# Re-spacing the background gate scatters over the blocks, and a longer, uneven lag between the two matmul stages of the dense expert block

A Trainium2 kernel in raw Bass, reviewed for correctness before it was run.

## The reference

~~~python
import math
import jax, jax.numpy as jnp
from jax import lax
import numpy as np
D_MODEL = 1024
BATCH = 1
SEQ = 1024
DEPTH = 1
DEC_BATCH = 1
DEC_SEQ = 32
PAST_LEN = 256
CHUNK = 64
Q_BLOCK = 128
SB_HEADS = 8
SB_HEAD_DIM = 64
SB_WIDTH = SB_HEADS * SB_HEAD_DIM
MLA_HEADS = 8
MLA_NOPE_DIM = 64
MLA_ROPE_DIM = 32
MLA_V_DIM = 64
MLA_Q_LORA = 384
MLA_KV_LORA = 256
MLA_WIDTH = MLA_HEADS * MLA_V_DIM
ROPE_THETA = 10000.0
PEER_HEADS = 8
PEER_N_KEYS = 128
PEER_N_EXPERTS = PEER_N_KEYS * PEER_N_KEYS
PEER_TOPK = 16
PEER_KEY_DIM = 256
PEER_HALF = PEER_KEY_DIM // 2
PEER_BLOCK = 128
ALPHA = (2.0 * DEPTH) ** 0.25
BETA = (8.0 * DEPTH) ** -0.25
EPS = 1e-5
NEG_INF = -1e30
IN_SIZES = (SB_WIDTH, SB_WIDTH, SB_WIDTH, MLA_Q_LORA, MLA_KV_LORA, MLA_ROPE_DIM, D_MODEL, D_MODEL)
IN_SPLITS = tuple(int(s) for s in np.cumsum(IN_SIZES)[:-1])
IN_WIDTH = int(sum(IN_SIZES))
kernel_name = "hybrid_stickbreak_mla_peer_stream_step"
def layer_norm(x, g, b):
    xf = x.astype(jnp.float32)
    mu = jnp.mean(xf, axis=-1, keepdims=True)
    var = jnp.mean(jnp.square(xf - mu), axis=-1, keepdims=True)
    return ((xf - mu) * lax.rsqrt(var + EPS) * g.astype(jnp.float32) + b.astype(jnp.float32)).astype(x.dtype)
def rms_norm(x, g):
    xf = x.astype(jnp.float32)
    ms = jnp.mean(jnp.square(xf), axis=-1, keepdims=True)
    return (xf * lax.rsqrt(ms + EPS) * g.astype(jnp.float32)).astype(x.dtype)
def rope(x, pos):
    half = x.shape[-1] // 2
    inv = ROPE_THETA ** (-jnp.arange(half, dtype=jnp.float32) / half)
    ang = pos.astype(jnp.float32)[:, None] * inv[None, :]
    shape = (ang.shape[0],) + (1,) * (x.ndim - 3) + (half,)
    cos = jnp.cos(ang).reshape(shape).astype(x.dtype)
    sin = jnp.sin(ang).reshape(shape).astype(x.dtype)
    x1, x2 = x[..., :half], x[..., half:]
    return jnp.concatenate([x1 * cos - x2 * sin, x1 * sin + x2 * cos], axis=-1)
def sweep_queries(attend, q_arrays, q_pos):
    tq = q_pos.shape[0]
    if tq <= Q_BLOCK or tq % Q_BLOCK != 0:
        return attend(*q_arrays, q_pos)
    nb = tq // Q_BLOCK
    def split(a):
        return jnp.swapaxes(a.reshape((a.shape[0], nb, Q_BLOCK) + a.shape[2:]), 0, 1)
    blocks = tuple(split(a) for a in q_arrays) + (q_pos.reshape(nb, Q_BLOCK),)
    out = lax.map(lambda args: attend(*args), blocks)
    out = jnp.swapaxes(out, 0, 1)
    return out.reshape((out.shape[0], tq) + out.shape[3:])
def stick_breaking_attend(q, k, v, q_pos, k_pos):
    z = jnp.einsum('bqhd,bkhd->bhqk', q, k, preferred_element_type=jnp.float32) * (SB_HEAD_DIM ** -0.5)
    causal = k_pos[None, :] < q_pos[:, None]
    log_beta = jax.nn.log_sigmoid(z)
    log_one_minus = jnp.where(causal, jax.nn.log_sigmoid(-z), 0.0)
    suffix = lax.cumsum(log_one_minus, axis=3, reverse=True) - log_one_minus
    a = jnp.where(causal, jnp.exp(log_beta + suffix), 0.0)
    return jnp.einsum('bhqk,bkhd->bqhd', a.astype(v.dtype), v)
def mla_attend(q_nope, q_pe, k_nope, k_pe, v, q_pos, k_pos):
    s = (jnp.einsum('bqhd,bkhd->bhqk', q_nope, k_nope, preferred_element_type=jnp.float32)
         + jnp.einsum('bqhr,bkr->bhqk', q_pe, k_pe, preferred_element_type=jnp.float32))
    s = s * ((MLA_NOPE_DIM + MLA_ROPE_DIM) ** -0.5)
    mask = (k_pos // CHUNK)[None, :] <= (q_pos // CHUNK)[:, None]
    p = jax.nn.softmax(jnp.where(mask, s, NEG_INF), axis=-1)
    return jnp.einsum('bhqk,bkhd->bqhd', p.astype(v.dtype), v)
def peer(h, peer_wq, peer_sub_keys, peer_u, peer_v):
    n = h.shape[0]
    nb = -(-n // PEER_BLOCK)
    hp = jnp.pad(h, ((0, nb * PEER_BLOCK - n), (0, 0))).reshape(nb, PEER_BLOCK, D_MODEL)
    def block(xb):
        q = (xb @ peer_wq).reshape(PEER_BLOCK, PEER_HEADS, 2, PEER_HALF)
        s = jnp.einsum('thcd,hckd->thck', q, peer_sub_keys, preferred_element_type=jnp.float32)
        s1, i1 = lax.top_k(s[:, :, 0], PEER_TOPK)
        s2, i2 = lax.top_k(s[:, :, 1], PEER_TOPK)
        cand_s = (s1[..., :, None] + s2[..., None, :]).reshape(PEER_BLOCK, PEER_HEADS, PEER_TOPK * PEER_TOPK)
        cand_i = (i1[..., :, None] * PEER_N_KEYS + i2[..., None, :]).reshape(PEER_BLOCK, PEER_HEADS, PEER_TOPK * PEER_TOPK)
        top_s, top_pos = lax.top_k(cand_s, PEER_TOPK)
        experts = jnp.take_along_axis(cand_i, top_pos, axis=-1)
        g = jax.nn.softmax(top_s, axis=-1).astype(xb.dtype)
        u = peer_u[experts]
        act = jax.nn.gelu(jnp.einsum('thkd,td->thk', u, xb), approximate=False)
        v = peer_v[experts]
        return jnp.einsum('thk,thkd->td', g * act, v)
    out = lax.map(block, hp).reshape(nb * PEER_BLOCK, D_MODEL)
    return out[:n]
def layer(x, q_pos, past, w_in, q_norm_g, w_uq, kv_norm_g, w_uk, w_uv, w_oa, w_ob, w_out,
          ln1_g, ln1_b, peer_wq, peer_sub_keys, peer_u, peer_v, ln2_g, ln2_b):
    b, t, _ = x.shape
    proj = x @ w_in
    sb_q, sb_k, sb_v, c_q, c_kv, k_r, g_a, g_b = jnp.split(proj, IN_SPLITS, axis=-1)
    sb_q = sb_q.reshape(b, t, SB_HEADS, SB_HEAD_DIM)
    sb_k = sb_k.reshape(b, t, SB_HEADS, SB_HEAD_DIM)
    sb_v = sb_v.reshape(b, t, SB_HEADS, SB_HEAD_DIM)
    q = (rms_norm(c_q, q_norm_g) @ w_uq).reshape(b, t, MLA_HEADS, MLA_NOPE_DIM + MLA_ROPE_DIM)
    q_nope = q[..., :MLA_NOPE_DIM]
    q_pe = rope(q[..., MLA_NOPE_DIM:], q_pos)
    ckv = rms_norm(c_kv, kv_norm_g)
    kpe = rope(k_r, q_pos)
    new_state = (sb_k, sb_v, ckv, kpe)
    if past is None:
        k_sb, v_sb, ckv_all, kpe_all = new_state
        k_pos = q_pos
    else:
        p_k, p_v, p_ckv, p_kpe = past
        k_sb = jnp.concatenate([p_k, sb_k], axis=1)
        v_sb = jnp.concatenate([p_v, sb_v], axis=1)
        ckv_all = jnp.concatenate([p_ckv, ckv], axis=1)
        kpe_all = jnp.concatenate([p_kpe, kpe], axis=1)
        k_pos = jnp.concatenate([jnp.arange(p_k.shape[1], dtype=jnp.int32), q_pos])
    tk = ckv_all.shape[1]
    k_nope = (ckv_all @ w_uk).reshape(b, tk, MLA_HEADS, MLA_NOPE_DIM)
    v_mla = (ckv_all @ w_uv).reshape(b, tk, MLA_HEADS, MLA_V_DIM)
    o_a = sweep_queries(lambda qb, pb: stick_breaking_attend(qb, k_sb, v_sb, pb, k_pos), (sb_q,), q_pos)
    o_b = sweep_queries(lambda qn, qe, pb: mla_attend(qn, qe, k_nope, kpe_all, v_mla, pb, k_pos),
                        (q_nope, q_pe), q_pos)
    merged = (jax.nn.sigmoid(g_a) * (o_a.reshape(b, t, SB_WIDTH) @ w_oa)
              + jax.nn.sigmoid(g_b) * (o_b.reshape(b, t, MLA_WIDTH) @ w_ob))
    h = layer_norm(ALPHA * x + merged @ w_out, ln1_g, ln1_b)
    ff = peer(h.reshape(b * t, D_MODEL), peer_wq, peer_sub_keys, peer_u, peer_v).reshape(b, t, D_MODEL)
    y = layer_norm(ALPHA * h + ff, ln2_g, ln2_b)
    return y, new_state
def setup_inputs(seed: int = 0) -> dict:
    key = jax.random.key(seed)
    ks = jax.random.split(key, 24)
    nrm = jax.random.normal
    f32 = jnp.float32
    w_in = jnp.concatenate([
        nrm(ks[0], (DEPTH, D_MODEL, 2 * SB_WIDTH), f32) * D_MODEL ** -0.5,
        nrm(ks[1], (DEPTH, D_MODEL, SB_WIDTH), f32) * (D_MODEL ** -0.5 * BETA),
        nrm(ks[2], (DEPTH, D_MODEL, IN_WIDTH - 3 * SB_WIDTH), f32) * D_MODEL ** -0.5,
    ], axis=-1)
    return {
        "x_prompt": nrm(ks[3], (BATCH, SEQ, D_MODEL), f32),
        "x_sample": nrm(ks[4], (DEC_BATCH, DEC_SEQ, D_MODEL), f32),
        "cache_sb_k": nrm(ks[5], (DEPTH, DEC_BATCH, PAST_LEN, SB_HEADS, SB_HEAD_DIM), f32),
        "cache_sb_v": nrm(ks[6], (DEPTH, DEC_BATCH, PAST_LEN, SB_HEADS, SB_HEAD_DIM), f32) * BETA,
        "cache_mla_ckv": nrm(ks[7], (DEPTH, DEC_BATCH, PAST_LEN, MLA_KV_LORA), f32),
        "cache_mla_kpe": nrm(ks[8], (DEPTH, DEC_BATCH, PAST_LEN, MLA_ROPE_DIM), f32),
        "w_in": w_in,
        "q_norm_g": 1.0 + 0.01 * nrm(ks[9], (DEPTH, MLA_Q_LORA), f32),
        "w_uq": nrm(ks[10], (DEPTH, MLA_Q_LORA, MLA_HEADS * (MLA_NOPE_DIM + MLA_ROPE_DIM)), f32) * MLA_Q_LORA ** -0.5,
        "kv_norm_g": 1.0 + 0.01 * nrm(ks[11], (DEPTH, MLA_KV_LORA), f32),
        "w_uk": nrm(ks[12], (DEPTH, MLA_KV_LORA, MLA_HEADS * MLA_NOPE_DIM), f32) * MLA_KV_LORA ** -0.5,
        "w_uv": nrm(ks[13], (DEPTH, MLA_KV_LORA, MLA_HEADS * MLA_V_DIM), f32) * (MLA_KV_LORA ** -0.5 * BETA),
        "w_oa": nrm(ks[14], (DEPTH, SB_WIDTH, D_MODEL), f32) * (SB_WIDTH ** -0.5 * BETA),
        "w_ob": nrm(ks[15], (DEPTH, MLA_WIDTH, D_MODEL), f32) * (MLA_WIDTH ** -0.5 * BETA),
        "w_out": nrm(ks[16], (DEPTH, D_MODEL, D_MODEL), f32) * (D_MODEL ** -0.5 * BETA),
        "ln1_g": 1.0 + 0.01 * nrm(ks[17], (DEPTH, D_MODEL), f32),
        "ln1_b": 0.01 * nrm(ks[18], (DEPTH, D_MODEL), f32),
        "peer_wq": nrm(ks[19], (DEPTH, D_MODEL, PEER_HEADS * PEER_KEY_DIM), f32) * D_MODEL ** -0.5,
        "peer_sub_keys": nrm(ks[20], (DEPTH, PEER_HEADS, 2, PEER_N_KEYS, PEER_HALF), f32) * PEER_HALF ** -0.5,
        "peer_u": nrm(ks[21], (DEPTH, PEER_N_EXPERTS, D_MODEL), f32) * D_MODEL ** -0.5,
        "peer_v": nrm(ks[22], (DEPTH, PEER_N_EXPERTS, D_MODEL), f32) * BETA,
        "ln2_g": 1.0 + 0.01 * nrm(ks[23], (DEPTH, D_MODEL), f32),
        "ln2_b": 0.01 * nrm(jax.random.fold_in(ks[23], 1), (DEPTH, D_MODEL), f32),
    }
def reference(x_prompt, x_sample, cache_sb_k, cache_sb_v, cache_mla_ckv, cache_mla_kpe,
              w_in, q_norm_g, w_uq, kv_norm_g, w_uk, w_uv, w_oa, w_ob, w_out, ln1_g, ln1_b,
              peer_wq, peer_sub_keys, peer_u, peer_v, ln2_g, ln2_b):
    past_len = cache_sb_k.shape[2]
    pos_prompt = jnp.arange(x_prompt.shape[1], dtype=jnp.int32)
    pos_sample = past_len + jnp.arange(x_sample.shape[1], dtype=jnp.int32)
    y_p, y_s = x_prompt, x_sample
    states_p, states_s = [], []
    for l in range(DEPTH):
        w = (w_in[l], q_norm_g[l], w_uq[l], kv_norm_g[l], w_uk[l], w_uv[l], w_oa[l], w_ob[l], w_out[l],
             ln1_g[l], ln1_b[l], peer_wq[l], peer_sub_keys[l], peer_u[l], peer_v[l], ln2_g[l], ln2_b[l])
        y_p, st_p = layer(y_p, pos_prompt, None, *w)
        past = (cache_sb_k[l], cache_sb_v[l], cache_mla_ckv[l], cache_mla_kpe[l])
        y_s, st_s = layer(y_s, pos_sample, past, *w)
        states_p.append(st_p)
        states_s.append(st_s)
    sb_k_p = jnp.stack([s[0] for s in states_p])
    sb_v_p = jnp.stack([s[1] for s in states_p])
    ckv_p = jnp.stack([s[2] for s in states_p])
    kpe_p = jnp.stack([s[3] for s in states_p])
    sb_k_s = jnp.stack([s[0] for s in states_s])
    sb_v_s = jnp.stack([s[1] for s in states_s])
    ckv_s = jnp.stack([s[2] for s in states_s])
    kpe_s = jnp.stack([s[3] for s in states_s])
    return (y_p, y_s, sb_k_p, sb_v_p, ckv_p, kpe_p, sb_k_s, sb_v_s, ckv_s, kpe_s)
_drawn_inputs = setup_inputs
def setup_inputs(seed=0):
    import zlib
    import numpy as np
    out = dict(_drawn_inputs(seed))
    spreads = {}
    factors = {'cache_sb_k': 4.814,
     'cache_sb_v': 2.985,
     'cache_mla_kpe': 2.955,
     'q_norm_g': 8.0,
     'kv_norm_g': 5.64,
     'ln2_g': 5.734,
     'ln2_b': 5.545}
    for name, (base, spread) in spreads.items():
        noise = np.random.default_rng([zlib.crc32(name.encode()), seed]).standard_normal(out[name].shape)
        drawn = base * np.exp(spread * noise) if base else spread * noise
        out[name] = __import__('jax').numpy.asarray(drawn.astype(out[name].dtype))
    for name, factor in factors.items():
        out[name] = (out[name] * factor).astype(out[name].dtype)
    return out
~~~

## The kernel before

This version passed the check below.

Parts that the change does not touch are left out, as marked.

~~~python
from contextlib import ExitStack
import concourse.bass as bass
from concourse import mybir
F32 = mybir.dt.float32
BF16 = mybir.dt.bfloat16
U32 = mybir.dt.uint32
ALU = mybir.AluOpType
ACT = mybir.ActivationFunctionType
AX = mybir.AxisListType.X
P = 128
D = 1024
KC = D // P
SEQ, NEW, PAST = 1024, 32, 256
TOKENS = SEQ + NEW
TILES = SEQ // P
SAMPLE = TILES
HEADS, HD = 8, 64
SBW = HEADS * HD
QL, KVL, RD = 384, 256, 32
QC, VC = QL // P, KVL // P
MD = HD + RD
CHUNK = 64
PKEYS, TOPK, EXPERTS = 128, 16, 128 * 128
ET = EXPERTS // P
ALPHA = 2.0 ** 0.25
EPS = 1e-5
MLA_SCALE = float(MD) ** -0.5
FAR = -1.0e30
LOWEST = -3.0e38
WIDE, FIRST = 8, 0xF8
GROUPS = ((0, 1, SAMPLE), (2, 3, 4), (5, 6, 7))
DENSE_TILES = (1, 2, 3)
DENSE = len(DENSE_TILES)
GATHERED = (0, SAMPLE, 4, 5, 6, 7)
EXP_LN = "natural_log_exp_and_others"
FG = 108512
SCORE_STAGES = 6
def rows_of(tile):
    return P if tile < TILES else NEW
class Memory:
    BASE = 16512
# ... lines 42 to 63 left out
def sems(nc, stack, *names, ids=None):
    return [stack.enter_context(nc.semaphore(n, num=None if ids is None else next(ids))) for n in names]
def banks(nc, stack, name, n):
    return [stack.enter_context(nc.psum_tensor(f"{name}{i}", [P, 512], F32)) for i in range(n)]
def hybrid_stream_step(nc, a):
    mem = Memory(nc)
    a["mla_keys"] = nc.dram_tensor("mla_keys", (MD, HEADS, SEQ), F32).ap()
    a["mla_values"] = nc.dram_tensor("mla_values", (SEQ, SBW), F32).ap()
    a["h_rows"] = nc.dram_tensor("h_rows", (TOKENS, D), F32).ap()
    a["peer_scores"] = nc.dram_tensor("peer_scores", ((TILES + 1) * HEADS, P, 2 * PKEYS), F32).ap()
    a["dense_hT"] = nc.dram_tensor("dense_hT", (P, KC, P * DENSE), F32).ap()
    a["sample_sums"] = nc.dram_tensor("sample_sums", (P, D), F32).ap()
# ... lines 76 to 89 left out
    with ExitStack() as s:
# ... lines 91 to 103 left out
        for g in groups:
            f = spaces[g.n]
            project(nc, mem, a, m, f, g, bg, groups[:g.n])
            stick_attend(nc, mem, a, m, f, g, bg, groups[:g.n + 1])
            mla_project(nc, mem, a, m, f, g, bg)
            mla_attend(nc, mem, a, m, f, g, bg)
            merge_norm(nc, mem, a, m, f, g, bg)
            score_experts(nc, mem, a, m, f, g, bg, list(zip(groups, spaces))[g.n + 1:g.n + 2])
        dense_experts(nc, mem, a, m, bg)
def foreground(mem, g):
# ... lines 114 to 129 left out
    f["w_out"] = at(f"w_out{n}", FG + 36864, [P, KC, D])
    f["ln1_g"] = at(f"ln1_g{n}", FG + 69632, [P, D])
    f["ln1_b"] = at(f"ln1_b{n}", FG + 73728, [P, D])
    f["hT"] = at(f"hT{n}", FG + 86016, [P, KC, W])
    f["xT"] = at(f"xT{n}", FG + 38912, [P, KC, W])
    f["w_in"] = [at(f"w_in_block{2 * n + i}", FG + 51200 + 16384 * i, [P, KC, 512]) for i in range(2)]
    f["w_o"] = [at(f"w_o{5 * n + i}", FG + x, [P, 2, 4, P]) for i, x in enumerate((99712, 104416 - FG, 0, 4096, 8192))]
    f["gates"] = [at(f"gates{4 * n + i}", FG + x, [P, 2, W]) for i, x in enumerate((82432, 77824, 12288, 15360))]
    halves = ((77824, 81920), (99712, 104416 - FG), (0, 4096), (8192, 12288))
    f["wq"] = [[at(f"wq_half{8 * n + 2 * i + c}", FG + x, [P, KC // 2, 2 * PKEYS]) for c, x in enumerate(xs)] for i, xs in enumerate(halves)]
    f["sub"] = at(f"sub_keysT_first{n}", FG + 98304, [P, 2, PKEYS])
    f["subs"] = at(f"sub_keysT_all{n}", FG + 31744, [P, HEADS - 1, 2, PKEYS])
    return f
class Experts:
    RING, LAG = 9, 4
    NORM_AFTER = 10
    IDS = 176
    SLOTS, FLATS = 22, 8
    STAGE_OPS = (2, 4, 2, 4, 1, 2, 1, 3, 2, 1, 1, 1)
    SOFTMAX_AFTER, INDEX_AFTER = 6, 11
    SHARES = (
        ((1, "project"), 42, 1, 9, 10), ((1, "stick"), 18, 2, 5, 38), ((1, "mla_project"), 6, 1, 1, 16), ((1, "mla"), 18, 1, 4, 34),
        ((1, "merge"), 17, 1, 2, 26), ((1, "scores"), 27, 1, 3, 12),
        ((2, "project"), 40, 1, 9, 44), ((2, "stick"), 26, 2, 6, 72), ((2, "mla_project"), 7, 1, 2, 26), ((2, "mla"), 25, 1, 5, 70),
        ((2, "merge"), 20, 1, 2, 48), ((2, "scores"), 29, 1, 0, 40),
        ((3, "dense"), 1000, 1, 24, 16),
    )
    def __init__(self, nc, mem, stack, a, m):
        self.nc, self.a, self.m = nc, a, m
        self.ring = mem.at("expert_rows", 4064, [P, self.RING, 2 * D])
        self.h = [mem.at(f"h_tile{i}", 77792 + 4096 * i, [P, D]) for i in range(2)]
        self.acc = [mem.at(f"ff_sum{i}", 85984 + 4096 * i, [P, D]) for i in range(2)]
        self.sc = [mem.at(f"expert_scores{i}", 94176 + 1024 * i, [P, 2, PKEYS]) for i in range(2)]
        at = lambda name, offset, shape, dtype=F32: mem.at(name, 96224 + offset, shape, dtype)
        self.best = at("best", 0, [P, 2, TOPK])
        self.besti = at("best_index", 128, [P, 2, TOPK], U32)
        self.pos = at("pair_position", 384, [P, TOPK], U32)
        self.keyed = at("keyed_index", 448, [P, 2, TOPK + 1], U32)
        self.pick = at("picked", 704, [P, 2, TOPK], U32)
        self.expert = at("expert_f", 832, [P, TOPK])
        self.top = at("top_scores", 896, [P, TOPK])
        self.exps = at("top_exps", 960, [P, TOPK])
        self.left = at("scores_left", 1024, [P, 2, PKEYS])
        self.cand = at("pair_scores", 2048, [P, WIDE * TOPK + TOPK - WIDE])
        self.cand2 = at("pair_scores_left", 3072, [P, WIDE * TOPK + TOPK - WIDE])
        self.apart = at("key_distances", 1536, [P, 2, TOPK, TOPK + 1], U32)
        small = lambda name, k, dtype=F32: mem.at(name, 100320 + 64 * k, [P, TOPK], dtype)
        self.index = [small(f"picked_index{i}", i, U32) for i in range(self.SLOTS)]
        self.gate = [small(f"expert_gate{i}", 22 + i) for i in range(self.SLOTS)]
# ... lines 179 to 189 left out
        self.shift = mem.at("minus_log_sum", 3488, [P, 1])
        (self.fine, self.soft, self.shared, self.indexed, self.dotted, self.gelud, self.weighed, self.used, self.sum_set,
         self.step, self.log_done, self.rstd_done, self.bias_done, self.scaled, self.gained, self.y_done) = sems(
            nc, stack, "route_step", "softmax_step", "gates_ready", "index_ready", "dotted", "gelu_done", "coef_done", "place_used", "ff_sum_set",
# ... lines 194 to 202 left out
    def lay_out(self):
        self.units = [(n, t, h) for n, t in enumerate(GATHERED) for h in (range(HEADS) if t != SAMPLE else (0, 4))]
        self.n_rows = TOPK * len(self.units)
        self.tile_first = {n: min(u for u, x in enumerate(self.units) if x[0] == n) * TOPK for n in range(len(GATHERED))}
        self.tile_last = {n: max(u for u, x in enumerate(self.units) if x[0] == n) * TOPK + TOPK - 1 for n in range(len(GATHERED))}
        self.normed = [n for n, t in enumerate(GATHERED) if t != SAMPLE]
        self.places, self.place_of, self.gains_at = [], {}, {}
# ... lines 210 to 219 left out
        for p, (kind, _) in enumerate(self.places):
            total[p % self.RING] += 16 if kind == "row" else 32
            self.landed.append(total[p % self.RING])
        self.n_steps = self.n_rows + self.LAG + self.NORM_AFTER + 3
        self.norm_at = {self.tile_last[n] + self.LAG: n for n in self.normed}
        freed = {}
        for p, (kind, x) in enumerate(self.places):
            step = x + self.LAG if kind == "row" else self.tile_last[x] + self.LAG + self.NORM_AFTER + 1
            freed.setdefault(step, []).append(p + self.RING)
        self.fetch_at = {step: [p for p in ps if p < len(self.places)] for step, ps in freed.items()}
        heads = lambda *tiles: [(t, h) for h in range(HEADS) for t in tiles]
        ahead = lambda first, *others: [(first, 0)] + [
            x for h in range(HEADS) for x in ([(first, h + 1)] if h + 1 < HEADS else []) + [(t, h) for t in others]]
        self.routes = [*ahead(0, 1), *heads(SAMPLE), *ahead(4, 2, 3), *heads(5), *heads(6), *heads(7)]
        self.N_STAGES = len(self.STAGE_OPS)
        count, self.count = 0, {}
# ... lines 236 to 240 left out
        self.dense_routes = [r for r, (t, h) in enumerate(self.routes) if t in DENSE_TILES]
        self.beside, row, quantum = {}, 0, 0
        for block, rows, batch, heads, _ in self.SHARES:
            rows = min(rows, self.n_steps - row)
            quanta = min(heads * self.N_STAGES, len(self.routes) * self.N_STAGES - quantum)
            self.beside[block] = []
            end, routed = row + rows, quantum + quanta
            while row < end or quantum < routed:
                m = min(batch, end - row)
                due = self.routed_before(row + m - 1) if row < end else 0
                if row == end or quantum < due or (routed - quantum) * rows > (end - row) * quanta:
                    assert quantum < routed, (block, row, quantum, due)
                    self.beside[block].append(("route", *divmod(quantum, self.N_STAGES)))
                    quantum += 1
                else:
                    self.beside[block].append(("rows", row, m))
                    row += m
        assert row == self.n_steps and quantum == len(self.routes) * self.N_STAGES, (row, self.n_steps, quantum)
        self.lay_out_loads()
    def lay_out_loads(self):
        home = {t: n for n, tiles in enumerate(GROUPS) for t in tiles}
        points = [(block, i, e) for block, *_ in self.SHARES for i, e in enumerate(self.beside[block])]
        opened = {g: next(k for k, (block, _, _) in enumerate(points) if block[0] > g) for g in range(len(GROUPS))}
        k_of = {e: k for k, (_, _, e) in enumerate(points) if e[0] == "route"}
        k_of |= {("row", s): k for k, (_, _, e) in enumerate(points) if e[0] == "rows" for s in range(e[1], e[1] + e[2])}
        key = lambda k: (points[k][0], points[k][1])
        self.scores_at, self.h_at, self.scatter_at = {}, {}, {}
        for r, (t, h) in enumerate(self.routes):
            k = max(k_of["route", r - 1, 0] if r >= 2 else 0, opened[home[t]])
            assert k <= k_of["route", r, 0], (r, t, h)
            self.scores_at.setdefault(key(k), []).append(r)
        for n, t in enumerate(GATHERED):
            k = max(k_of["row", self.tile_first[n - 1] + 8] if n >= 2 else 0, opened[home[t]])
            assert n == 0 or k < k_of["row", self.tile_first[n]], (n, t)
            self.h_at.setdefault(key(k), []).append(n)
        waiting, credit = [], 0.0
        share = {block: gates / min(len(self.beside[block]), 90) for block, _, _, _, gates in self.SHARES}
        for k, (block, i, e) in enumerate(points):
            credit += share[block]
            while waiting and credit >= 1:
                credit -= 1
                self.scatter_at.setdefault(key(k), []).append(waiting.pop(0))
            credit = min(credit, 4.0)
            if e[0] == "route" and e[1] in self.dense_routes and e[2] == self.N_STAGES - 1:
                waiting += [(e[1], c) for c in range(TOPK)]
        assert not waiting
    def routed_before(self, row):
        u = min(row + self.RING - self.LAG + 5, self.n_rows - 1) // TOPK
        return (self.route_of_unit[u] + 1) * self.N_STAGES
    def stage_ids(self, block):
        return range(self.IDS + 40 * (block % 2), self.IDS + 40 * (block % 2) + 40)
    def clear_last(self, pool):
        if self.blocks >= 2:
            pool.sem_clear(self.stage_ids(self.blocks))
    def begin(self, g, stage):
        self.ids = iter(self.stage_ids(self.blocks))
        self.blocks += 1
        self.block = (g, stage)
        self.events = self.beside.get(self.block, [])
        self.at, self.last_part = {"DVE": 0, "ACT": 0}, 0
        self.table = None
    def upto(self, engine, part):
        start, end = self.at[engine], int(len(self.events) * part + 1e-6)
        self.at[engine] = max(start, end)
        return self.events[start:end]
    def dve(self, part):
        for e in self.upto("DVE", part):
            if e[0] == "rows":
                for s in range(e[1], e[1] + e[2]):
                    self.dve_row(self.nc.vector, s)
            else:
                self.route_stage(self.nc.vector, e[1], e[2])
    def act(self, part):
        for e in self.upto("ACT", self.last_part if part < 1 else 1):
            if e[0] == "rows":
                self.act_rows(self.nc.scalar, range(e[1], e[1] + e[2]))
            elif e[2] == self.SOFTMAX_AFTER:
                self.act_softmax(self.nc.scalar, e[1])
            elif e[2] == self.INDEX_AFTER:
                self.act_index(self.nc.scalar, e[1])
        self.last_part = part
    def exp_ln(self, act):
        if self.table != EXP_LN:
# ... lines 324 to 372 left out
    def store(self, pool, s):
# ... lines 374 to 378 left out
        n = GATHERED.index(SAMPLE)
        if s == self.tile_last[n] + self.LAG + 1:
            pool.wait_ge(self.used, self.place_of[self.tile_last[n]] + 1)
            pool.dma_start(self.a["sample_sums"], self.acc[n % 2][:]).then_inc(self.y_out[n], 16)
# ... lines 383 to 393 left out
    def act_softmax(self, act, r):
# ... lines 395 to 408 left out
        act.wait_ge(self.soft, 4 * r + 4)
        for out, part, picks in self.outputs(r, self.gate, self.gate_s, self.dgate):
            gates = act.activation(out, self.top[part, picks], ACT.Exp, bias=self.shift[part, :])
        gates.then_inc(self.shared, 1)
    def act_index(self, act, r):
        t, h = self.routes[r]
        act.wait_ge(self.fine, self.count[r, self.INDEX_AFTER])
        for out, part, picks in self.outputs(r, self.index, self.index_s, self.flat):
            if t in DENSE_TILES:
                d = DENSE_TILES.index(t)
                index = act.activation(out, self.expert[part, picks], ACT.Identity, bias=self.m["token"][:, d:d + 1], scale=float(P * DENSE))
            else:
                index = act.copy(out, self.expert[part, picks])
        index.then_inc(self.indexed, 1)
    def outputs(self, r, plain, sample, dense):
        t, h = self.routes[r]
        if t in DENSE_TILES:
            return [(dense[self.dense_routes.index(r) % self.FLATS][:], slice(0, P), slice(0, TOPK))]
        if t == SAMPLE:
            packed = slice(4 * (h % 4), 4 * (h % 4) + 4)
# ... lines 429 to 452 left out
    def activate(self, act, rows):
# ... lines 454 to 463 left out
        for c in range(k, k + m):
            act.activation(self.coef[:, c:c + 1], self.gel[:, c:c + 1], ACT.Identity, scale=gate[:, c:c + 1]).then_inc(self.weighed, 1)
    def set_sum(self, act, n):
        act.wait_ge(self.h_in[n], 64 if GATHERED[n] == SAMPLE else 16)
# ... lines 468 to 486 left out
    def dve_row(self, dve, s):
# ... lines 488 to 498 left out
        self.norm_on_dve(dve, s)
        y = s - self.LAG
        if 0 <= y < self.n_rows:
            n, t, h = self.units[y // TOPK]
# ... lines 503 to 505 left out
            if p > 0:
                dve.wait_ge(self.used, p)
            dve.wait_ge(self.weighed, y + 1)
            dve.scalar_tensor_tensor(total, self.ring[:, p % self.RING, D:2 * D], self.coef[:, y % TOPK:y % TOPK + 1], total,
                                     ALU.mult, ALU.add).then_inc(self.used, 1)
# ... lines 511 to 599 left out
def project(nc, mem, a, m, f, g, bg, earlier):
    bg.begin(g.n, "project")
    with ExitStack() as s:
        W = g.width
# ... lines 604 to 606 left out
        NB = 8
# ... lines 608 to 620 left out
        N = len(plan)
# ... lines 622 to 760 left out
        def _(act):
            n = done = 0
            load(act, 1, 1)
            for e, (b, kind, col, j) in enumerate(plan):
# ... lines 765 to 791 left out
                bg.act((e + 1) / N)
def fill_zeros(pool, a, m, part, parts):
    cells = a["gates_by_expert"].rearrange("(n p r c) o -> n p r (c o)", p=P, r=4, c=1024)
    fills = EXPERTS * P * DENSE // (P * 4096)
    for n in range(fills * part // parts, fills * (part + 1) // parts):
        pool.dma_start(cells[n], m["zero"][:].unsqueeze(1).broadcast_to([P, 4, 1024])).then_inc(m["zero_done"], 16)
def stick_attend(nc, mem, a, m, f, g, bg, upto):
    bg.begin(g.n, "stick")
    with ExitStack() as s:
# ... lines 801 to 808 left out
        N = len(items)
        E, S, R, A = 4, 6, 8, 4
# ... lines 811 to 815 left out
        Z = 6
# ... lines 817 to 823 left out
        rest_upto = lambda n: sum(1 for k in range(n + 1) if not items[k][7])
        def scores(u):
            for x in range(4):
                for n in (2 * u, 2 * u + 1):
# ... lines 828 to 859 left out
        def _(sp):
            sp.wait_ge(m["out_stored"], 16 * sum(2 * len(x.runs) + 1 + x.sample for x in upto))
        @block.gpsimd
        def _(pool):
# ... lines 864 to 911 left out
        def _(dve):
            ends = [n for n in range(N) if items[n][7]]
            zeros = 0
            for t in range(N + 6):
                n = t - 6
                if n == ends[0]:
                    for i in range(4):
                        dve.wait_ge(m["gate_stored"][i], 16 * 4 * sum(len(x.runs) for x in upto))
                if n in ends:
                    i, nq, key, rows, vt, diag, par, last = items[n]
# ... lines 922 to 924 left out
                if t < N:
# ... lines 926 to 931 left out
                    nc.vector.scalar_tensor_tensor(own, zb[t % Z][0:rows, cols], 0.0, e[t % E][0:rows, cols],
                                                   ALU.max, ALU.add).then_inc(sp_done, 1)
                    dve.wait_ge(sp_done, t + 1)
                    if diag:
# ... lines 936 to 950 left out
def mla_project(nc, mem, a, m, f, g, bg):
    bg.begin(g.n, "mla_project")
    with ExitStack() as s:
# ... lines 954 to 967 left out
        NB = 6
# ... lines 969 to 983 left out
        N = len(plan)
# ... lines 985 to 1092 left out
        def _(dve):
# ... lines 1094 to 1101 left out
            for n, (kind, h, at, width) in enumerate(plan):
                if kind in "rs":
# ... lines 1104 to 1106 left out
                    side = kind == "s"
                    nc.vector.tensor_tensor(part[side][:], ps[n % NB][:, 0:W], f["sin" if side else "cos"][:], ALU.mult).then_inc(turned, 1)
                if kind == "s":
                    dve.wait_ge(turned, 2 * h + 2)
                    for x in range(4):
                        quarter = slice(RD * x, RD * (x + 1))
                        nc.vector.tensor_tensor(f["mqT"][HD:MD, 4 * h + x, :], part[0][quarter, :], part[1][quarter, :], ALU.add).then_inc(roped, 1)
                bg.dve((n + 1) / N)
def mla_attend(nc, mem, a, m, f, g, bg):
    bg.begin(g.n, "mla")
    with ExitStack() as s:
        items = [(i, h) for i in g.tiles for h in range(HEADS)]
        N = len(items)
# ... lines 1120 to 1130 left out
        sp = [s.enter_context(nc.psum_tensor(f"score_ps{3 * g.n + i}", [P, 1024], F32)) for i in range(3)]
# ... lines 1132 to 1140 left out
        def _(sp):
# ... lines 1142 to 1144 left out
            for to, at, n in g.runs:
                sp.dma_start(f["gates"][0][:, :, to:to + n], a["gatesT"].rearrange("(g k p) t -> k p g t", g=2, p=P)[0][:, :, at:at + n]).then_inc(m["sig0_in"], 16)
            sp.wait_ge(m["mla_stored"], 32 * min(g.n + 1, len(GROUPS) - 1))
        @block.gpsimd
        def _(pool):
# ... lines 1150 to 1155 left out
        def _(pe):
            def scores(t):
                i, h = items[t]
                r = rows_of(i)
# ... lines 1160 to 1197 left out
        def _(act):
            for t in range(N + 2):
# ... lines 1200 to 1210 left out
                if 0 <= n < N:
# ... lines 1212 to 1215 left out
                    for y, part in enumerate(parts(i)):
                        act.wait_ge(t_done, copies_before[n] + y + 1)
                        if i < TILES:
                            nc.scalar.copy(pT[n % 3][:, 512 * y:512 * y + P * len(part)], tp[:, 0:P * len(part)]).then_inc(t_copied, 1)
                        else:
                            nc.scalar.copy(pT[n % 3][0:NEW, 0:r], tp[0:NEW, 0:r])
# ... lines 1222 to 1233 left out
        def _(dve):
            cut = 0
            for t in range(N + 2):
                if t < N:
# ... lines 1238 to 1241 left out
                    if i < TILES:
                        nc.vector.memset(sp[t % 3][0:CHUNK, nk - CHUNK:nk], -FAR).then_inc(masked, 1)
                        cut += 1
                        dve.wait_ge(masked, cut)
                    nc.vector.tensor_reduce(nm[0:r, t:t + 1], sp[t % 3][0:r, 0:nk], AX, ALU.min).then_inc(nm_done, 1)
                n = t - 2
                if n >= 0 and items[n][1] == HEADS - 1:
# ... lines 1249 to 1260 left out
def merge_norm(nc, mem, a, m, f, g, bg):
    bg.begin(g.n, "merge")
    with ExitStack() as s:
        W, T = g.width, len(g.tiles)
        WB, GB = 5, 4
# ... lines 1266 to 1284 left out
        after = {0: [], **{j: [(j - 1, n) for n in range(T)] for j in range(1, 5)}, 5: [(4, 0)], 6: [(5, 0), (4, 1)],
                 7: [(6, 0), (5, 1), (7, 0), (6, 1), (7, 1), (4, 2), (5, 2), (6, 2), (7, 2)]}
        share = lambda j: 0.93 * (j + 1) / KC
        block = s.enter_context(nc.Block(no_gpsimd_drain=True))
        @block.sync
        def _(sp):
# ... lines 1291 to 1331 left out
            for n, t in enumerate(g.tiles):
                sp.wait_ge(h_done, n + 1)
                sp.dma_start(a["h_rows"][P * t:P * t + rows_of(t), :], x[n][0:rows_of(t), :]).then_inc(m["h_stored"][n % 2], 16)
                if t in dense:
                    d = P * DENSE_TILES.index(t)
                    sp.wait_ge(t_copied, 2 * (n + 1))
# ... lines 1338 to 1386 left out
        def _(act):
            act.wait_ge(ri_turned, 1)
            nc.scalar.copy(riT[0:HEADS, :], ps[4][0:HEADS, 0:W]).then_inc(ri_copied, 1)
            for j in range(KC):
# ... lines 1391 to 1396 left out
                if j >= 2:
                    bg.act(share(j - 1))
            bg.act(share(KC - 1))
            bg.act(share(KC - 1))
            for n in range(T + 1):
                if n < T:
# ... lines 1403 to 1418 left out
        def _(dve):
# ... lines 1420 to 1422 left out
            for j in range(KC):
# ... lines 1424 to 1427 left out
                for i in range(2):
                    nc.vector.tensor_tensor(part[2 * (j % 2) + i][:], mp[i][:, 0:W], sig[j % GB][:, i, :], ALU.mult).then_inc(gated, 1)
                dve.wait_ge(gated, 2 * (j + 1))
                nc.vector.tensor_tensor(f["mergedT"][:, j, :], part[2 * (j % 2)][:], part[2 * (j % 2) + 1][:], ALU.add).then_inc(merged, 1)
                bg.dve(share(j))
            dve.wait_ge(ln_in, 32)
            for n, t in enumerate(g.tiles):
# ... lines 1435 to 1453 left out
def score_experts(nc, mem, a, m, f, g, bg, following):
    bg.begin(g.n, "scores")
    with ExitStack() as s:
        W, T = g.width, len(g.tiles)
# ... lines 1458 to 1461 left out
        SB = SCORE_STAGES
# ... lines 1463 to 1467 left out
        sub_in, = sems(nc, s, "sub_keys_in", ids=bg.ids)
        sc_out, stored = m["scores_stored"], HEADS * sum(len(tiles) for tiles in GROUPS[:g.n]) // SB
        per = 3 if g.sample else 2
        copies = 2 + 2 * g.sample
# ... lines 1472 to 1474 left out
        def _(sp):
# ... lines 1476 to 1488 left out
            for h in range(4, HEADS):
                sp.wait_ge(q_filled, 2 * (h - 3))
                load_queries(sp, a, wq[h % 4], h, wq_in[h % 4])
            sp.wait_ge(m["hT_stored"], 16 * sum(t in DENSE_TILES for tiles in GROUPS[:g.n + 1] for t in tiles))
        @block.gpsimd
        def _(pool):
# ... lines 1495 to 1536 left out
                        if g.sample:
                            nc.scalar.copy(qT[h % 2][:, c, real:wide].rearrange("p (q n) -> p q n", q=4),
                                           src[:, real:real + NEW].unsqueeze(1).broadcast_to([P, 4, NEW])).then_inc(q_copied, 1)
                if h >= 1:
                    for x in range(T):
                        n = T * (h - 1) + x
                        act.wait_ge(scored, n + 1)
                        if n >= SB:
                            act.wait_ge(sc_out[n % SB], 16 * (stored + n // SB))
                        nc.scalar.copy(stage[n % SB][:], scp[n % 4][:, 0:2 * PKEYS]).then_inc(kept, 1)
                        act.wait_ge(kept, n + 1)
                        act.dma_start(a["peer_scores"][g.tiles[x] * HEADS + h - 1], stage[n % SB][:]).then_inc(sc_out[n % SB], 16)
                        bg.act((n + 1) / units)
        @block.vector
        def _(dve):
            for n in range(units):
                bg.dve((n + 1) / units)
def dense_experts(nc, mem, a, m, bg):
    bg.begin(len(GROUPS), "dense")
    with ExitStack() as s:
        W = P * DENSE
        LAG, AHEAD = 8, 2
        KB, VB, GB, AB = 5, 5, 4, LAG + 5
        keys, hTd, keys_in = m["key_columns"], m["dense_hT_in"], m["keys_in"]
        vals = [mem.at(f"dense_value_rows{i}", FG + 4096 * i, [P, D]) for i in range(VB)]
        gts = [mem.at(f"dense_gates{i}", FG + 20480 + 1536 * i, [P, W]) for i in range(GB)]
        w = [mem.at(f"dense_weights{i}", FG + (26624 + 1536 * i if i < 8 else 71680 + 1536 * (i - 8)), [P, W]) for i in range(AB)]
        st = mem.at("stats_last", FG + 103936, [P, DENSE + 1, 16])
        y = [mem.at(f"y_tile{i}", FG + 51200 + 4096 * i, [P, D]) for i in range(DENSE + 1)]
        ln_g, ln_b = (mem.at(n, FG + 38912 + 4096 * i, [P, D]) for i, n in enumerate(("ln2_g", "ln2_b")))
        up = banks(nc, s, "dense_act_ps", 2)
        out = [s.enter_context(nc.psum_tensor(f"dense_out_ps{i}", [P, D], F32)) for i in range(DENSE)]
        (filled, gelud, gated, v_filled, summed, res, step, log_done, rstd_done, centred, y_done, y_out, tile_summed) = sems(
            nc, s, "dense_filled", "dense_gelu", "dense_weighed", "dense_out_filled", "sample_summed", "l_res", "l_step", "l_log",
            "l_rstd", "l_centred", "l_done", "l_out", "dense_tile_summed", ids=bg.ids)
        vals_in = sems(nc, s, *[f"dense_values_in{i}" for i in range(VB)], ids=bg.ids)
        gts_in = sems(nc, s, *[f"dense_gates_in{i}" for i in range(GB)], ids=bg.ids)
        hd_in, s_in, ln_in = sems(nc, s, "dense_h_in", "sample_sums_in", "ln2_in", ids=bg.ids)
        block = s.enter_context(nc.Block())
        order = [SAMPLE, *DENSE_TILES]
        part = lambda it: min(1.0, (min(it + 1, ET) + max(0, it + 1 - LAG)) / (2 * ET - 10))
        @block.sync
        def _(sp):
            table = a["experts"].rearrange("(n p) c -> n p c", p=P)
            gates_of = a["gates_by_expert"].rearrange("(n p t) o -> n p (t o)", p=P, t=W)
            for it in range(ET + LAG):
                if 2 <= it < ET:
                    if it >= KB:
                        sp.wait_ge(filled, it - KB + 1)
                    sp.dma_start(keys[it % KB][:], a["key_columns"][it]).then_inc(keys_in[it % KB], 16)
                e = it - LAG + 4
                if 0 <= e < ET:
                    if e == 0:
                        wait_for_scores(sp, m, len(GROUPS))
                        for d in range(DENSE):
                            sp.wait_ge(bg.added[d], HEADS * TOPK * 16)
                    if e >= GB:
                        sp.wait_ge(gated, e - GB + 1)
                    sp.dma_start(gts[e % GB][:], gates_of[e]).then_inc(gts_in[e % GB], 16)
                    if e >= VB:
                        sp.wait_ge(v_filled, e - VB + 1)
                    sp.dma_start(vals[e % VB][:], table[e][:, D:2 * D]).then_inc(vals_in[e % VB], 16)
                if it == ET:
                    sp.wait_ge(filled, ET)
                    sp.dma_start(ln_g[:], a["ln2_g"].partition_broadcast(P)).then_inc(ln_in, 16)
                    sp.dma_start(ln_b[:], a["ln2_b"].partition_broadcast(P)).then_inc(ln_in, 16)
                    sp.wait_ge(bg.y_out[GATHERED.index(SAMPLE)], 16)
                    for q in range(4):
                        sp.dma_start(y[q][0:NEW, :], a["sample_sums"][NEW * q:NEW * (q + 1), :]).then_inc(s_in, 16)
            sp.wait_ge(summed, 3)
            for d, t in enumerate(DENSE_TILES):
                sp.dma_start(y[1 + d][:], a["h_rows"][P * t:P * (t + 1), :]).then_inc(hd_in, 16)
            for k, t in enumerate(order):
                r = rows_of(t)
                sp.wait_ge(y_done, k + 1)
                sp.dma_start(a["out_y"][P * t:P * t + r, :], y[k][0:r, :]).then_inc(y_out, 16)
            sp.wait_ge(y_out, 16 * len(order))
            for n in bg.normed:
                sp.wait_ge(bg.y_out[n], 16)
        @block.gpsimd
        def _(pool):
# ... lines 1618 to 1620 left out
        def _(pe):
            def sums(e, d):
                for half in range(2):
                    mm = nc.tensor.matmul(out[d][:, 512 * half:512 * (half + 1)], w[e % AB][:, P * d:P * (d + 1)],
                                          vals[e % VB][:, 512 * half:512 * (half + 1)], start=(e == 0), stop=(e == ET - 1))
                return mm
            pe.wait_ge(m["hTd_in"], 16)
            for it in range(ET + LAG - VB):
                if it < ET:
                    pe.wait_ge(keys_in[it % KB], 16 * (it // KB + 1))
                    if it >= 2:
                        pe.wait_ge(gelud, it - 1)
                    for k in range(KC):
                        mm = nc.tensor.matmul(up[it % 2][:, 0:W], keys[it % KB][:, k, :], hTd[:, k, :], start=(k == 0), stop=(k == KC - 1))
                    mm.then_inc(filled, 1)
                e = it - LAG
                if e >= 0:
                    pe.wait_ge(gated, e + 1)
# ... lines 1639 to 1642 left out
            for d in range(DENSE):
                for e in range(ET - VB, ET):
                    if d == 0:
                        pe.wait_ge(gated, e + 1)
# ... lines 1647 to 1657 left out
        def _(act):
            wait_for_scores(act, m, len(GROUPS))
            for it in range(ET + LAG):
                if it < ET:
                    act.wait_ge(filled, it + 1)
                    if it >= AB:
                        act.wait_ge(v_filled, it - AB + 1)
                    bg.table = ACT.Gelu
                    nc.scalar.activation(w[it % AB][:], up[it % 2][:, 0:W], ACT.Gelu).then_inc(gelud, 1)
                bg.act(part(it))
            for k in range(len(order)):
                root(act, k)
        @block.vector
        def _(dve):
            def residual(k):
                r = rows_of(order[k])
                if k >= 1:
                    for c in range(2):
                        cols = slice(512 * c, 512 * (c + 1))
                        nc.vector.scalar_tensor_tensor(y[k][:, cols], y[k][:, cols], ALPHA, out[k - 1][:, cols], ALU.mult, ALU.add).then_inc(res, 1)
                for c in range(2):
                    if k >= 1:
                        dve.wait_ge(res, 2 * (k - 1) + c + 1)
                    nc.vector.bn_stats(st[0:r, k, 6 * c:6 * c + 6], y[k][0:r, 512 * c:512 * (c + 1)]).then_inc(step, 1)
                dve.wait_ge(step, 3 * k + 2)
                nc.vector.bn_aggr(st[0:r, k, 12:14], st[0:r, k, 0:12]).then_inc(step, 1)
            def finish(k):
                r = rows_of(order[k])
                row, s_ = y[k][0:r, :], st[0:r, k, :]
                dve.wait_ge(step, 3 * k + 3)
                nc.vector.scalar_tensor_tensor(row, row, s_[:, 12:13], ln_g[0:r, :], ALU.subtract, ALU.mult).then_inc(centred, 1)
                dve.wait_ge(centred, k + 1)
                dve.wait_ge(rstd_done, k + 1)
                nc.vector.scalar_tensor_tensor(row, row, s_[:, 15:16], ln_b[0:r, :], ALU.mult, ALU.add).then_inc(y_done, 1)
            for it in range(ET + LAG):
                e = it - LAG + AHEAD
                if 0 <= e < ET:
                    dve.wait_ge(gelud, e + 1)
                    dve.wait_ge(gts_in[e % GB], 16 * (e // GB + 1))
                    nc.vector.tensor_tensor(w[e % AB][:], w[e % AB][:], gts[e % GB][:], ALU.mult).then_inc(gated, 1)
                bg.dve(part(it))
                if it == ET + LAG - 6:
                    dve.wait_ge(s_in, 64)
                    for q in range(1, 4):
                        nc.vector.tensor_tensor(y[0][0:NEW, :], y[0][0:NEW, :], y[q][0:NEW, :], ALU.add).then_inc(summed, 1)
                        dve.wait_ge(summed, q)
            dve.wait_ge(ln_in, 32)
            dve.wait_ge(hd_in, 16 * DENSE)
            for k in range(len(order)):
                if k >= 1:
                    dve.wait_ge(tile_summed, k)
                residual(k)
                finish(k)
def kernel(x_prompt, x_sample, cache_sb_k, cache_sb_v, cache_mla_ckv, cache_mla_kpe, w_in, q_norm_g, w_uq, kv_norm_g,
           w_uk, w_uv, w_oa, w_ob, w_out, ln1_g, ln1_b, peer_wq, peer_sub_keys, peer_u, peer_v, ln2_g, ln2_b):
    import numpy as np
    import concourse.bacc as bacc
    from concourse.bass_utils import run_bass_kernel_spmd
# ... lines 1716 to 1754 left out
    a = {k: nc.dram_tensor(f"in_{k}", v.shape, F32, kind="ExternalInput").ap() for k, v in arrays.items()}
    a["gates_by_expert"] = nc.dram_tensor("gates_by_expert", (EXPERTS * P * DENSE, 1), F32).ap()
    a["dense_acts"] = nc.dram_tensor("dense_acts", (EXPERTS, P * DENSE), F32).ap()
    a["gatesT"] = nc.dram_tensor("gatesT", (2 * D, TOKENS), F32).ap()
    outs = {"out_y": (TOKENS, D), "out_kT": (SBW, TOKENS), "out_v": (TOKENS, SBW), "out_ckvT": (KVL, TOKENS), "out_kpeT": (RD, TOKENS)}
    for k, shape in outs.items():
        a[k] = nc.dram_tensor(k, shape, F32, kind="ExternalOutput").ap()
# ... lines 1762 to 1771 left out
~~~

## The change

The gate scatters of the dense tiles are paced by estimated work, four units per expert row and one per routing stage, instead of per event, with the credit carried over capped at 1.0. Part of them moves out of the crowded second group into the start of the dense block. To give them time, the dense block runs its second stage 20 tiles behind the first. It then catches up near the end by weighing up to six tiles ahead, and spreads its background work over more of the loop.

~~~diff
--- before.py
+++ after.py
@@ -147,13 +147,13 @@
     SLOTS, FLATS = 22, 8
     STAGE_OPS = (2, 4, 2, 4, 1, 2, 1, 3, 2, 1, 1, 1)
     SOFTMAX_AFTER, INDEX_AFTER = 6, 11
     SHARES = (
-        ((1, "project"), 42, 1, 9, 10), ((1, "stick"), 18, 2, 5, 38), ((1, "mla_project"), 6, 1, 1, 16), ((1, "mla"), 18, 1, 4, 34),
-        ((1, "merge"), 17, 1, 2, 26), ((1, "scores"), 27, 1, 3, 12),
-        ((2, "project"), 40, 1, 9, 44), ((2, "stick"), 26, 2, 6, 72), ((2, "mla_project"), 7, 1, 2, 26), ((2, "mla"), 25, 1, 5, 70),
-        ((2, "merge"), 20, 1, 2, 48), ((2, "scores"), 29, 1, 0, 40),
-        ((3, "dense"), 1000, 1, 24, 16),
+        ((1, "project"), 42, 1, 9, 16), ((1, "stick"), 18, 2, 5, 38), ((1, "mla_project"), 6, 1, 1, 16), ((1, "mla"), 18, 2, 4, 34),
+        ((1, "merge"), 17, 1, 2, 24), ((1, "scores"), 27, 1, 3, 16),
+        ((2, "project"), 40, 1, 9, 52), ((2, "stick"), 26, 2, 6, 58), ((2, "mla_project"), 7, 1, 2, 20), ((2, "mla"), 25, 2, 5, 50),
+        ((2, "merge"), 20, 1, 2, 20), ((2, "scores"), 29, 1, 0, 18),
+        ((3, "dense"), 1000, 1, 24, 80),
     )
     def __init__(self, nc, mem, stack, a, m):
         self.nc, self.a, self.m = nc, a, m
         self.ring = mem.at("expert_rows", 4064, [P, self.RING, 2 * D])
@@ -273,15 +273,16 @@
             k = max(k_of["row", self.tile_first[n - 1] + 8] if n >= 2 else 0, opened[home[t]])
             assert n == 0 or k < k_of["row", self.tile_first[n]], (n, t)
             self.h_at.setdefault(key(k), []).append(n)
         waiting, credit = [], 0.0
-        share = {block: gates / min(len(self.beside[block]), 90) for block, _, _, _, gates in self.SHARES}
+        work = lambda e: 4.0 * e[2] if e[0] == "rows" else 1.0
+        share = {block: gates / min(sum(work(e) for e in self.beside[block]), 280.0) for block, _, _, _, gates in self.SHARES}
         for k, (block, i, e) in enumerate(points):
-            credit += share[block]
+            credit += share[block] * work(e)
             while waiting and credit >= 1:
                 credit -= 1
                 self.scatter_at.setdefault(key(k), []).append(waiting.pop(0))
-            credit = min(credit, 4.0)
+            credit = min(credit, 1.0)
             if e[0] == "route" and e[1] in self.dense_routes and e[2] == self.N_STAGES - 1:
                 waiting += [(e[1], c) for c in range(TOPK)]
         assert not waiting
     def routed_before(self, row):
@@ -1554,9 +1555,9 @@
 def dense_experts(nc, mem, a, m, bg):
     bg.begin(len(GROUPS), "dense")
     with ExitStack() as s:
         W = P * DENSE
-        LAG, AHEAD = 8, 2
+        LAG, CATCH_UP = 20, 16
         KB, VB, GB, AB = 5, 5, 4, LAG + 5
         keys, hTd, keys_in = m["key_columns"], m["dense_hT_in"], m["keys_in"]
         vals = [mem.at(f"dense_value_rows{i}", FG + 4096 * i, [P, D]) for i in range(VB)]
         gts = [mem.at(f"dense_gates{i}", FG + 20480 + 1536 * i, [P, W]) for i in range(GB)]
@@ -1573,9 +1574,12 @@
         gts_in = sems(nc, s, *[f"dense_gates_in{i}" for i in range(GB)], ids=bg.ids)
         hd_in, s_in, ln_in = sems(nc, s, "dense_h_in", "sample_sums_in", "ln2_in", ids=bg.ids)
         block = s.enter_context(nc.Block())
         order = [SAMPLE, *DENSE_TILES]
-        part = lambda it: min(1.0, (min(it + 1, ET) + max(0, it + 1 - LAG)) / (2 * ET - 10))
+        ahead = lambda it: 2 + min(4, max(0, it - (ET + LAG - CATCH_UP)))
+        weighed = lambda it: min(ET, max(0, it - LAG + ahead(it) + 1))
+        part = lambda it: ((min(it + 1, ET) + max(0, it + 1 - LAG)) / (2 * ET + 3) if it < ET + LAG - 6 else
+                           0.985 if it == ET + LAG - 6 else 1.0)
         @block.sync
         def _(sp):
             table = a["experts"].rearrange("(n p) c -> n p c", p=P)
             gates_of = a["gates_by_expert"].rearrange("(n p t) o -> n p (t o)", p=P, t=W)
@@ -1583,17 +1587,18 @@
                 if 2 <= it < ET:
                     if it >= KB:
                         sp.wait_ge(filled, it - KB + 1)
                     sp.dma_start(keys[it % KB][:], a["key_columns"][it]).then_inc(keys_in[it % KB], 16)
-                e = it - LAG + 4
-                if 0 <= e < ET:
+                for e in range(weighed(it + 1), weighed(it + 2)):
                     if e == 0:
                         wait_for_scores(sp, m, len(GROUPS))
                         for d in range(DENSE):
                             sp.wait_ge(bg.added[d], HEADS * TOPK * 16)
                     if e >= GB:
                         sp.wait_ge(gated, e - GB + 1)
                     sp.dma_start(gts[e % GB][:], gates_of[e]).then_inc(gts_in[e % GB], 16)
+                e = it - LAG + 4
+                if 0 <= e < ET:
                     if e >= VB:
                         sp.wait_ge(v_filled, e - VB + 1)
                     sp.dma_start(vals[e % VB][:], table[e][:, D:2 * D]).then_inc(vals_in[e % VB], 16)
                 if it == ET:
@@ -1689,10 +1694,9 @@
                 dve.wait_ge(centred, k + 1)
                 dve.wait_ge(rstd_done, k + 1)
                 nc.vector.scalar_tensor_tensor(row, row, s_[:, 15:16], ln_b[0:r, :], ALU.mult, ALU.add).then_inc(y_done, 1)
             for it in range(ET + LAG):
-                e = it - LAG + AHEAD
-                if 0 <= e < ET:
+                for e in range(weighed(it - 1), weighed(it)):
                     dve.wait_ge(gelud, e + 1)
                     dve.wait_ge(gts_in[e % GB], 16 * (e // GB + 1))
                     nc.vector.tensor_tensor(w[e % AB][:], w[e % AB][:], gts[e % GB][:], ALU.mult).then_inc(gated, 1)
                 bg.dve(part(it))
~~~

## The check

The check is the build for the chip, then a run in the instruction-level simulator with its race detector on. The run must end, and the outputs must be finite and agree with the reference within bounds. The ways it can end:

A. it passes
B. a data race: two accesses to the same memory (SBUF, PSUM or DRAM) that nothing orders, a PSUM bank conflict among them
C. a semaphore race: a wait that different increments can meet, or an increment or clear that is not ordered with a wait and can change what the wait sees
D. deadlock or hang: instructions wait on each other for ever, whether the build finds the cycle, the simulator stops, or the run times out
E. NaN or inf turns up in an output or on the way
F. wrong values: finite, but they differ from the reference by more than the check allows
G. a read of memory that was never written or still holds another tile's data, or an access out of bounds
H. the build refuses the kernel: no space, an operand or instruction that the hardware rules do not allow, or a check of the builder such as low-precision accumulation
I. the chip stops the program with an error

## The review, before the run

**Memory.** `AB = LAG + 5` is now 25, so `dense_weights` 8 to 24 occupy FG+71680 to FG+97792, below `stats_last` at FG+103936. `ln_g`, `ln_b` and `y` are loaded only after `sp.wait_ge(filled, ET)`. That fits keys and `hTd` (20480 + 12288 bytes) living in FG+38912 to FG+71680. The `act` engine runs `wait_for_scores` before it writes any `w`. Safe as far as shown.

**Dense indices.** `weighed` is 0 up to trip 17, 1 at 18, 115 at 132, 117 at 133, 123 at 136 and 128 from 141. The DVE and SP ranges each cover 0..127 once. `gts` reuse is held by `gated, e - GB + 1`, `vals` by `v_filled`. `w[it % AB]` waits for sums of tile `it - 25`, which PE issues at trip `it - 5`. Safe.

**End of loop.** `part` reaches 1.0 at trip 143 on both ACT and DVE, and `summed` is set at trip 142. Safe.

**Batch 2 in mla.** In group 2 this block starts at row 201, so batches (207, 208) and (223, 224) straddle a 16-row unit. Earlier batches began on even rows. Whether `act_rows` splits by unit before `activate` is not visible. This is a second doubt.

**Scatters against the first gate load (least trust).** At e = 0, SP waits for `bg.added[d]` to reach `HEADS * TOPK * 16` for every d, so all 384 scatters must land before `gts[0]`. That happens at SP trip 16, since `range(weighed(17), weighed(18))` is (0, 1).

Count the scatters:
- Group 1 adds 128 and finishes them in its scores block.
- Group 2 adds 256, from 16 dense routes. Its gates sum to 52+58+20+50+20+18 = 218, and every block there has work below 280, so 218 is also the credit total.
- Route 26 finishes about 88 of 268 work units into project. About 17 credits are lost before it, since credit is capped at 1.0.
- About 201 are issued, so about 55 remain for dense. Even with no loss, at least 37 would remain.

Dense has 414 row steps and 288 routing stages, 702 events. Credit is 80/280 per work unit, so 55 scatters need about 189 units. With the `due` rule the order is 3 rows with 12 stages, 16 rows with 12 stages, 16 rows, 12 stages, then rows. 43 events hold 100 units, and 189 units are reached only near event 74.

How far can the background go before `gts[0]`?
- SP stops in trip 16 after loading keys 16. PE therefore fills tiles 0..16 only.
- ACT blocks in trip 17 on `act.wait_ge(filled, it + 1)`. Its last background call covered `part(15)` = 16/259, which is 43 events, or rows up to 293.
- DVE may run to `part(17)`, 48 events. Event 47 is row 298, whose accumulation needs `weighed` ≥ 295. ACT has given 294.
- `fetch_at[step]` refills a ring place freed by `dve_row` of that same step. The Pool queue is in order, so it should stall at event 47 waiting on `used`. By then about 35 of the 55 scatters are out.

This closes a cycle: SP waits on `added`, Pool on `used`, DVE on `weighed`, ACT on `filled`, PE on `keys_in`, which SP must load. About 20 scatters are stranded behind it. LAG 20 is too short; event 74 corresponds to about trip 23. The old gates, summing to 300 nominal in group 2, left no scatter for dense, so this wait never closed a loop.

The Pool loop is not shown. The forecast rests on its taking events in order, which `store(pool, s)`, `scores_at` and `h_at` all suggest.

**FLATS ring.** The backlog peaks near 72 scatters, under 8 × 16. Safe.

**Semaphores and numerics.** No new semaphore (25 of 40 ids used), and no arithmetic changes.

A 0.16, B 0.03, C 0.03, D 0.67, E 0.01, F 0.02, G 0.03, H 0.04, I 0.01.

Forecast: D.

## The result

The version deadlocked.

~~~text
DeadlockException: Deadlock detected!
simulate(): machine quiescent with 8 timeline(s) still parked — deadlock:
  core 0 I-18693: parked on SemWait { wait: SyncWait { sync_type: semaphore, id: 170, ant_name: Some("gates_added1"), wait_mode: sem_ge_imm, wait_value: Some(2048), wait_reg: None }, receive_overhead_ns: 0 }
  core 0 I-19669: parked on SemWait { wait: SyncWait { sync_type: semaphore, id: 137, ant_name: Some("place_used"), wait_mode: sem_ge_imm, wait_value: Some(294), wait_reg: None }, receive_overhead_ns: 8 }
  core 0 I-21882: parked on SemWait { wait: SyncWait { sync_type: semaphore, id: 127, ant_name: Some("key_columns_in2"), wait_mode: sem_ge_imm, wait_value: Some(64), wait_reg: None }, receive_overhead_ns: 12 }
  core 0 I-24201: parked on SemWait { wait: SyncWait { sync_type: semaphore, id: 176, ant_name: Some("dense_filled"), wait_mode: sem_ge_imm, wait_value: Some(18), wait_reg: None }, receive_overhead_ns: 8 }
  core 0 I-24203: parked on DeviceAcquire { device: Engine { engine: Activation, component: WAIT_STAGE }, role: OTHER, parts: DeviceParts { mask: 65535, mode: 0 } }
  core 0 I-24206: parked on DeviceAcquire { device: Engine { engine: Activation, component: WAIT_STAGE }, role: OTHER, parts: DeviceParts { mask: 65535, mode: 0 } }
  core 0 I-27390: parked on SemWait { wait: SyncWait { sync_type: semaphore, id: 141, ant_name: Some("y_rstd"), wait_mode: sem_ge_imm, wait_value: Some(2), wait_reg: None }, receive_overhead_ns: 7 }
  core 0 I-27392: parked on DeviceAcquire { device: Engine { engine: DVE, component: WAIT_STAGE }, role: OTHER, parts: DeviceParts { mask: 65535, mode: 0 } }
  Core 0: SP waits for PL, PL waits for DVE, DVE waits for ACT, ACT waits for PE, PE waits for SP.
  Core 0: SP is stuck at I-18693 (EventSemaphore, just before kernel.py:1598): gates_added1 (Sem170) is 1920 and must be >= 2048. PL I-19675 (DMACopy, kernel.py:393) would add 16, but comes 4 instructions after I-19669, where PL is stuck; 7 more instructions would add to it.
  Core 0: PL is stuck at I-19669 (EventSemaphore, just before kernel.py:372): place_used (Sem137) is 293 and must be >= 294. DVE I-27393 (TensorScalarPtr, kernel.py:510) would add 1, but comes 2 instructions after I-27390, where DVE is stuck; 383 more instructions would add to it.
  Core 0: DVE is stuck at I-27390 (TensorScalarPtr, kernel.py:529): y_rstd (Sem141) is 1 and must be >= 2. ACT I-24212 (Activation, kernel.py:481) would add 1, but comes 6 instructions after I-24201, where ACT is stuck; 3 more instructions would add to it.
[cut]
~~~

## The repair

A later version passed the same check. Against the failing version:

~~~diff
--- before.py
+++ after.py
@@ -144,21 +144,21 @@
     RING, LAG = 9, 4
     NORM_AFTER = 10
     IDS = 176
     SLOTS, FLATS = 22, 8
     STAGE_OPS = (2, 4, 2, 4, 1, 2, 1, 3, 2, 1, 1, 1)
     SOFTMAX_AFTER, INDEX_AFTER = 6, 11
     SHARES = (
         ((1, "project"), 42, 1, 9, 16), ((1, "stick"), 18, 2, 5, 38), ((1, "mla_project"), 6, 1, 1, 16), ((1, "mla"), 18, 2, 4, 34),
         ((1, "merge"), 17, 1, 2, 24), ((1, "scores"), 27, 1, 3, 16),
-        ((2, "project"), 40, 1, 9, 52), ((2, "stick"), 26, 2, 6, 58), ((2, "mla_project"), 7, 1, 2, 20), ((2, "mla"), 25, 2, 5, 50),
-        ((2, "merge"), 20, 1, 2, 20), ((2, "scores"), 29, 1, 0, 18),
-        ((3, "dense"), 1000, 1, 24, 80),
+        ((2, "project"), 40, 1, 9, 66), ((2, "stick"), 26, 2, 6, 58), ((2, "mla_project"), 7, 1, 2, 20), ((2, "mla"), 25, 2, 5, 50),
+        ((2, "merge"), 20, 1, 2, 22), ((2, "scores"), 29, 1, 0, 22),
+        ((3, "dense"), 1000, 1, 24, 112),
     )
     def __init__(self, nc, mem, stack, a, m):
         self.nc, self.a, self.m = nc, a, m
         self.ring = mem.at("expert_rows", 4064, [P, self.RING, 2 * D])
         self.h = [mem.at(f"h_tile{i}", 77792 + 4096 * i, [P, D]) for i in range(2)]
         self.acc = [mem.at(f"ff_sum{i}", 85984 + 4096 * i, [P, D]) for i in range(2)]
         self.sc = [mem.at(f"expert_scores{i}", 94176 + 1024 * i, [P, 2, PKEYS]) for i in range(2)]
         at = lambda name, offset, shape, dtype=F32: mem.at(name, 96224 + offset, shape, dtype)
         self.best = at("best", 0, [P, 2, TOPK])
~~~

## Why

**The fault.** The new `SHARES` leave 55 gate scatters for the dense block. They are spread too thinly there for SP's wait at e = 0.

The program order on each engine is:
- **SP**, trip 16: it loads keys 16. `for e in range(weighed(it + 1), weighed(it + 2))` is then (0, 1), so it runs `sp.wait_ge(bg.added[d], HEADS * TOPK * 16)`. Keys 17 come one trip later.
- **Pool**: the wait on `place_used` (I-19669) comes before the next scatter that SP needs (I-19675).
- **DVE**: the `y_rstd` wait (line 529) comes before the accumulation at line 510 that raises `place_used`.
- **ACT**, trip 17: `act.wait_ge(filled, it + 1)`, that is 18, comes before `bg.act(part(it))`. That call holds the `y_rstd` producer, I-24212.
- **PE**, trip 17: `key_columns_in2` ≥ 64 means 17 % 5 = 2 and 16·(17 // 5 + 1) = 64. This comes before the fill that would make `dense_filled` 18.

So SP waits for Pool, Pool for DVE, DVE for ACT, ACT for PE and PE for SP.

**The count.** In group 2, route 26 ends after 88 of project's 268 work units, with credit capped at 1.0. The credit from there is 1 + 180·52/268 + 58 + 20 + 50 + 20 + 18 = 201.9, so 201 of 256 scatters go out. That leaves 55 and a credit of 0.92.

Dense pays 80/280 per unit. Its first 43 events hold 100 units and end at row 293. Each later row adds 4. Through row 295 the credit is 0.92 + 108·0.2857 = 31.8, so 31 go out and 24 remain.

The tool agrees. `gates_added1` at 1920 is 120 of 128, so 8 scatters of route (2, 7) are missing. The queue is first in, first out, so the 16 of route (3, 7) must be missing too.

Row 296 is event 45. ACT's calls up to trip 16 cover events up to `part(15)`, which is 43, because `act` runs one call behind. DVE reaches event 45 in trip 16 and needs an ACT result from the stretch that ACT runs only in trip 17.

**The repair.** Only gate numbers change.
- Group 2: the credit becomes 1 + 180·66/268 + 58 + 20 + 50 + 22 + 22 = 217.3, so 39 scatters are left.
- Dense: the rate becomes 112/280 = 0.4, so the last scatter comes after about 97 units. That is before row 294 and inside what ACT has already served.

By the same count, 112 alone needs about 135 units, and the group 2 numbers alone also need about 135. With project and dense raised but merge and scores kept, the last scatter falls in event 45 itself. With either merge or scores raised as well, it falls by event 44, ahead of the stuck wait. So project, dense and at least one of merge and scores appear to be needed; none of these partial versions was run.

The repair cures this schedule rather than silencing the check. The structure stays: SP still blocks key loads behind Pool's progress, and no printed line asserts the margin. `assert not waiting` only requires that the scatters go out before the end.

`LAG`, `CATCH_UP`, the `part` formula, the cap of 1.0 and batch 2 in mla all survive the repair. LAG fixes where SP's wait falls and the cap loses early credit, so they shape the count, but neither had to change. Batch 2 in mla plays no part.

**Not settled.** The Pool loop, `norm_on_dve` and the layout of places are left out. That place 293 belongs to step 296 assumes one place for tile 0's gains before it. The match of 24 supports this but does not prove it.

## On a chip

It would hang on a chip as well: each of the five engines waits, in its own program order, for an increment that lies behind another engine's wait, and no timing changes that. This rests on the code and the tool's cycle. The Trainium skill's page "Debugging Trainium Hangs" names an unsatisfiable set of semaphore waits as a cause of kernel hangs, and such a run ends in a timeout.

## The review in hindsight

The review was right, and the step that decided it was setting two counts side by side. One was the 55 scatters left for dense, needing about 189 work units. The other was how far the background can run before `gts[0]`: "SP stops in trip 16 after loading keys 16. PE therefore fills tiles 0..16 only." The cycle it named, SP, Pool, DVE, ACT, PE, is the tool's cycle, and its "about 20" stranded scatters were 24.

One link differed. It wrote "Event 47 is row 298, whose accumulation needs `weighed` ≥ 295". DVE in fact stopped earlier, on `y_rstd`, before the accumulation at line 510. The call `self.norm_on_dve(dve, s)` stands ahead of that accumulation, and `norm_at` puts tile 4's norm at step 287 + 4 = 291, with later steps following. The printed lines therefore hinted at an ACT dependence near there; the body that holds the wait is left out.

"LAG 20 is too short" was one way to put it. The repair kept 20 and moved the scatters instead.

The second doubt, batches of two in mla, was groundless, since the repaired version keeps them and passes.

## What to carry to other kernels

When background work is re-paced across blocks, find every foreground wait for "all of it done". Count how much of it is issued in program order before the engines that feed it need something that comes only after that wait.
If the waiting queue also loads the data that drives those engines, late work can become a cycle and not just a delay.
An assertion that the work is all placed by the end says nothing about its being placed before the wait.
Here 24 of 384 scatters were stranded, so count with the real rates and caps, including credit lost while nothing was waiting.
